# A change to a kernel

A Trainium2 kernel in raw Bass. Each change is traced through the code before it is run; then its result is given, and at the end why.

## The inputs

From the reference program:

~~~python
D_MODEL = 1024
BATCH = 1
SEQ = 256
DEPTH = 2
DEC_BATCH = 8
DEC_SEQ = 1
PAST_LEN = 2048
PAGE_SIZE = 128
N_HEADS = 8
HEAD_K = D_MODEL // N_HEADS
HEAD_V = D_MODEL // N_HEADS
CHUNK = 32
CONV_W = 3
D_FF = 7 * D_MODEL // 2
N_EXPERTS = 8
TOP_K = 2
N_EVEN = (DEPTH + 1) // 2
N_ODD = DEPTH // 2
EPS = 1e-6
kernel_name = "hgrn2_shortconv_moe_hybrid_step"
F32 = jnp.float32
_drawn_inputs = setup_inputs
def setup_inputs(seed: int = 0) -> dict:
    key = jax.random.key(seed)
    ks = jax.random.split(key, 20)
    n = lambda k, s, sc: jax.random.normal(k, s, F32) * sc
    D = D_MODEL
    return {
        "x_prompt": n(ks[0], (BATCH, SEQ, D), 1.0),
        "x_sample": n(ks[1], (DEC_BATCH, DEC_SEQ, D), 1.0),
        "state_hgrn": n(ks[2], (DEC_BATCH, N_EVEN, N_HEADS, HEAD_K, HEAD_V), 0.5),
        "state_conv": n(ks[3], (DEC_BATCH, N_ODD, CONV_W - 1, D), 1.0),
        "norm_mix": 1.0 + n(ks[4], (DEPTH, D), 0.02),
        "norm_ffn": 1.0 + n(ks[5], (DEPTH, D), 0.02),
        "norm_final": 1.0 + n(ks[6], (D,), 0.02),
        "hgrn_w_in": n(ks[7], (N_EVEN, D, 4 * D), D ** -0.5),
        "hgrn_lb": n(ks[8], (DEPTH + 1, D), 0.1),
        "hgrn_g_norm": 1.0 + n(ks[9], (N_EVEN, D), 0.02),
        "hgrn_w_out": n(ks[10], (N_EVEN, D, D), D ** -0.5),
        "conv_w_in": n(ks[11], (N_ODD, D, 3 * D), D ** -0.5),
        "conv_w": n(ks[12], (N_ODD, CONV_W, D), CONV_W ** -0.5),
        "conv_w_out": n(ks[13], (N_ODD, D, D), D ** -0.5),
        "ffn_w1": n(ks[14], (N_EVEN, D, D_FF), D ** -0.5),
        "ffn_w3": n(ks[15], (N_EVEN, D, D_FF), D ** -0.5),
        "ffn_w2": n(ks[16], (N_EVEN, D_FF, D), D_FF ** -0.5),
        "moe_router": n(ks[17], (N_ODD, D, N_EXPERTS), D ** -0.5),
        "moe_w1": n(ks[18], (N_ODD, N_EXPERTS, D, D_FF), D ** -0.5),
        "moe_w3": n(jax.random.fold_in(ks[19], 0), (N_ODD, N_EXPERTS, D, D_FF), D ** -0.5),
        "moe_w2": n(jax.random.fold_in(ks[19], 1), (N_ODD, N_EXPERTS, D_FF, D), D_FF ** -0.5),
    }
def setup_inputs(seed=0):
    import zlib
    import numpy as np
    out = dict(_drawn_inputs(seed))
    spreads = {}
    factors = {}
    for name, (base, spread) in spreads.items():
        noise = np.random.default_rng([zlib.crc32(name.encode()), seed]).standard_normal(out[name].shape)
        drawn = base * np.exp(spread * noise) if base else spread * noise
        out[name] = __import__('jax').numpy.asarray(drawn.astype(out[name].dtype))
    for name, factor in factors.items():
        out[name] = (out[name] * factor).astype(out[name].dtype)
    return out
~~~

## The kernel

This version passes the check below. Parts that the changes do not touch are left out, as marked.

~~~python
from contextlib import ExitStack
import concourse.bass as bass
from concourse import mybir
ALU = mybir.AluOpType
ACT = mybir.ActivationFunctionType
AX = mybir.AxisListType
F32 = mybir.dt.float32
F32R = mybir.dt.float32r
BF16 = mybir.dt.bfloat16
I32 = mybir.dt.int32
P = 128
EPS = 1e-6
RAW = 3
SPLIT = 3
# ... lines 15 to 17 left out
def build(nc, x_prompt, x_sample, state_hgrn, state_conv, norm_mix, norm_ffn, norm_final,
# ... lines 19 to 21 left out
    D = x_prompt.shape[2]
    TP = x_prompt.shape[1]
    B = x_sample.shape[0]
    T = TP + B
    DT = D // P
    BLK = TP // P
    TT = BLK + 1
    CH = 32
    CPB = P // CH
# ... lines 31 to 33 left out
    FB = FF // FW
    E = moe_router.shape[2]
    CW = 4096
    PW = CW // 2
    rows = [P] * BLK + [B]
    C_IN, C_OUT = 0, 8
    C_FFN = C_OUT + 2
    C_CIN = C_FFN + 3 * FB
    C_COUT = C_CIN + 6
    C_MOE = C_COUT + 2
    JOB = 3 * FB
    SLOTS = 3 * P
    IN_ORDER = [2, 0, 4, 3, 1, 5, 6, 7]
    NORMS = ["mix0", "ffn0", "mix1"]
# ... lines 48 to 51 left out
    with ExitStack() as ctx:
        top = [(nc.sbuf_base + 63) // 64 * 64]
        def at(name, shape, dt, offset):
# ... lines 55 to 68 left out
        xT = keep("xT", [P, DT, T])
# ... lines 70 to 74 left out
        ident = keep("ident", [P, P])
        ones = keep("ones", [P, P])
        causal = keep("causal", [P, P])
        before = keep("before", [P, P])
        before_bf = keep("before_bf", [P, P], BF16)
        ones_bf = keep("ones_bf", [P, P], BF16)
        iota = keep("iota", [P, P])
# ... lines 82 to 86 left out
        eps = keep("eps", [P, 1])
# ... lines 88 to 131 left out
        (sq, sr), _ = region(N0, ("sq", [P, DT, T], F32), ("sr", [P, 2, T], F32))
# ... lines 133 to 137 left out
        UE = 2 + TP + 3 * B
        (zc, ue, yc, cg, cgr), o = region(
            R0, ("zc", [P, 2 * DT, T], F32), ("ue", [P, DT, UE], F32),
# ... lines 141 to 146 stand in the diff
        assert o <= xh_at
        (xs, xgh, xgl, xg, hs, hx, hth, htl), o = region(
            R0, ("xs", [P, TT, D], F32), ("xgh", [P, DT, P], F32R), ("xgl", [P, DT, P], F32R),
# ... lines 150 to 152 left out
        (lg, tk, oh1, oh2, sel, sel_bf, wt, iote, base, cnt, flag, idx, pm), o = region(
            o, ("lg", [P, TT, E], F32), ("tk", [P, 14, TT], F32), ("oh1", [P, TT, E], F32),
            ("oh2", [P, TT, E], F32), ("sel", [P, TT, E], F32),
            ("sel_bf", [P, TT, E], BF16), ("wt", [P, TT, E], F32),
            ("iote", [P, E], F32), ("base", [P, E], F32),
            ("cnt", [P, E], F32), ("flag", [P, NS + 8], I32), ("idx", [P, 2, TT], I32), ("pm", [P, TT, P], F32))
# ... lines 159 to 161 left out
        (gffn,), _ = region(W2_AT + 2 * size([P, PW], F32R), ("gffn", [P, D], F32))
# ... lines 163 to 168 left out
        def bufs(q):
            b = q % SPLIT_M
            return (whi[:, b, :], wlo[:, b, :]) if b < SPLIT else (
                whi2[:, b - SPLIT, :], wlo2[:, b - SPLIT, :])
        Q = [ctx.enter_context(nc.psum_tensor(f"Q{i}", [P, 4, 512], F32)) for i in range(2)]
        sems = {}
        def sem(name):
            if name not in sems:
                sems[name] = ctx.enter_context(nc.semaphore(name))
            return sems[name]
        uses = ["x0", "x1", "vec", "in0", "ss_mix0"] + [f"in{c}" for c in range(1, 5)]
# ... lines 180 to 186 stand in the diff
                n, group = n[:-2], int(n[-1])
            place[n] = (group, taken[group])
            taken[group] += 1
# ... lines 190 to 193 left out
        def quad(name):
            return Q[place[name][0]]
# ... lines 196 to 201 left out
        def before_quad(eng, name):
            _, nth = place[name]
            if nth:
                eng.wait_ge(quad_free(name), 2 * nth)
        def let_go(name):
            return quad_free(name)
        raw_loaded = [[sem(f"raw_loaded{i}_{half}") for half in range(2)] for i in range(RAW)]
        hi_done, lo_done, used = sem("hi_done"), sem("lo_done"), sem("pieces_used")
# ... lines 210 to 246 left out
        def _(sp):
# ... lines 248 to 334 left out
            for c in range(2):
                chunk(C_COUT + c, kp(conv_w_out[0])[:, :, FW * c:FW * (c + 1)])
            def expert(w, e, k0, kn):
                tiles = w.shape[2] // P
# ... lines 339 to 345 stand in the diff
                if not isinstance(k, int):
                    rows_in(k, row)
                chunk(n, expert(moe_w1, e, 0, DT)[:, :, 0:FW], 0)
# ... lines 349 to 371 left out
            sp.wait_ge(sem(f"y_rows{BLK}"), 1)
            sp.dma_start(y_sample[:, 0, :], yrows[0:B, BLK, :]).then_inc(sem("stored"), 16)
# ... lines 374 to 376 left out
            sp.wait_ge(sem("prompt_state_out"), 32)
            sp.wait_ge(sem("conv_out"), 48)
        @block.gpsimd
        def _(pool):
            g = nc.gpsimd
            made = sem("pool_made")
            g.memset(ident[:, :], 0.0).then_inc(made, 1)
            g.memset(ones[:, :], 1.0).then_inc(made, 1)
            g.memset(causal[:, :], 1.0).then_inc(made, 1)
            g.memset(before[:, :], 1.0).then_inc(made, 1)
            g.memset(eps[:, :], EPS).then_inc(made, 1)
# ... lines 388 to 390 left out
            g.affine_select(out=ident[:, :], in_=ident[:, :], compare_op=ALU.not_equal, fill=1.0,
                            base=0, pattern=[[-1, P]], channel_multiplier=1).then_inc(made, 1)
            c3 = causal[:, :].rearrange("p (c t) -> p c t", t=CH)
            g.affine_select(out=causal[:, :], in_=causal[:, :], compare_op=ALU.is_ge, fill=0.0,
                            base=0, pattern=[[1, P]], channel_multiplier=-1).then_inc(made, 1)
            g.affine_select(out=before[:, :], in_=before[:, :], compare_op=ALU.is_gt, fill=0.0,
                            base=0, pattern=[[1, P]], channel_multiplier=-1).then_inc(made, 1)
            pool.wait_ge(made, 9)
            g.affine_select(out=c3, in_=c3, compare_op=ALU.is_ge, fill=0.0,
                            base=0, pattern=[[-CH, CPB], [0, CH]], channel_multiplier=1
# ... lines 401 to 463 left out
            spread_values(15)
            pool.wait_ge(sem("xh_out"), 6)
# ... lines 466 to 473 stand in the diff
                        out=xg_rows[:, :],
                        out_offset=bass.IndirectOffsetOnAxis(ap=idx[0:rows[t], choice, t:t + 1], axis=0),
                        in_=xs[0:rows[t], t, :], in_offset=None).then_inc(sem("dispatched"), 16)
# ... lines 477 to 484 left out
        def _(act):
            a = nc.scalar
            emitted = [0]
            def hi(p, slot, half, buf):
                n3 = (p // 2) // RAW + 1 if isinstance(p, int) else None
                if n3 is not None:
                    act.wait_ge(raw_loaded[slot][half], 16 * n3)
                    if p >= SPLIT:
                        act.wait_ge(used, p - SPLIT + 1)
                a.activation(whi[:, buf, :], raw[:, slot, PW * half:PW * (half + 1)],
                             ACT.Copy).then_inc(hi_done, 1)
            def split_to(p):
                while emitted[0] < p:
                    q = emitted[0]
                    hi(q, (q // 2) % RAW, q % 2, q % SPLIT)
                    emitted[0] += 1
            def step(p):
                split_to(p + 1 + AHEAD)
                act.wait_ge(used, p + 1)
            def squares(which, j):
                act.wait_ge(sem("x_ready_" + which), j + 1)
                a.activation(squares_of(which)[0][:, 4 * j:4 * j + 4, :], xT[:, 4 * j:4 * j + 4, :], ACT.Square
                             ).then_inc(sem("squared"), 1)
# ... lines 508 to 513 left out
            def root(which):
                act.wait_ge(sem("squares_summed"), NORMS.index(which) + 1)
                a.activation(rs[:, :], ss_bank(which)[:, 0:T], ACT.Sqrt, bias=eps[:, :],
                             scale=1.0 / D).then_inc(sem("norm_rooted"), 1)
            act.wait_ge(sem("x_turned"), 1)
            a.activation(xT[:, 0:4, :], quad("x0")[:, :, 0:T], ACT.Copy).then_inc(sem("x_ready_mix0"), 1)
            act.wait_ge(sem("x_ready_mix0"), 1)
            act.sem_inc(let_go("x0"), 2)
            split_to(1)
            act.wait_ge(sem("x_turned"), 2)
            a.activation(xT[:, 4:8, :], quad("x1")[:, :, 0:T], ACT.Copy).then_inc(sem("x_ready_mix0"), 1)
            act.wait_ge(sem("x_ready_mix0"), 2)
            act.sem_inc(let_go("x1"), 2)
            act.wait_ge(sem("vec_turned"), 1)
            a.activation(vecs[:, :], quad("vec")[:, 0, 0:NV], ACT.Copy).then_inc(sem("vecs_copied"), 1)
            act.wait_ge(sem("vecs_copied"), 1)
            high_half("mix0", 0)
            a.activation(bufT[:, :, :, :].rearrange("p d b r -> p (d b r)"),
                         quad("vec")[:, 1, 0:2 * B * DT], ACT.Copy).then_inc(sem("vecs_copied"), 1)
# ... lines 533 to 555 left out
                              U[:, NC - 1, :, :]).then_inc(sem("prompt_state_out"), 16)
# ... lines 557 to 569 left out
            def root_o(g, b):
                act.wait_ge(sem("o_summed"), 3 * g + b + 1)
                a.activation(sums_of(oroot, g, b), sums_of(osum, g, b), ACT.Sqrt, bias=eps[:, :],
                             scale=1.0 / P).then_inc(sem("o_rooted"), 1)
# ... lines 574 to 584 left out
            def forget(j):
                act.wait_ge(sem("z_ready"), 2 * j + 1)
                act.wait_ge(sem("lb_ready"), 1)
                for h in range(4 * j, 4 * j + 4):
                    a.activation(z[:, DT + h, :], z[:, DT + h, :], ACT.Identity, bias=lbs[:, 4, h:h + 1],
                                 scale=lbs[:, 5, h:h + 1]).then_inc(sem("f_ready"), 1)
# ... lines 591 to 594 left out
            def keys(j):
                act.wait_ge(sem("f_ready"), 4 * j + 4)
                a.activation(kk[:, 4 * j:4 * j + 4, :], z[:, DT + 4 * j:DT + 4 * j + 4, :], ACT.Identity,
                             bias=ones[:, 0:1], scale=-1.0).then_inc(sem("kk_ready"), 1)
# ... lines 599 to 658 left out
            act.wait_ge(used, 2 * C_OUT + 4)
# ... lines 660 to 667 left out
            def ffn_high(b, w2_used, fh=fh):
                act.wait_ge(sem("fx_ready"), b + 1)
                if w2_used is not None:
                    act.wait_ge(used, w2_used)
                a.activation(fh[:, :, :], fx[:, :, :], ACT.Copy).then_inc(sem("fh_ready"), 1)
            def hi_rel(base, reg):
                n = base // 2
                act.wait_ge(raw_loaded[n % RAW][base % 2], (reg + (n // RAW + 1)) * 16)
                act.wait_ge(used, reg * 6 + (base - SPLIT + 1))
                a.activation(whi[:, base % SPLIT, :],
                             raw[:, n % RAW, PW * (base % 2):PW * (base % 2 + 1)],
                             ACT.Copy).then_inc(hi_done, 1)
# ... lines 680 to 709 left out
            act.dma_start(gffn[:, :], norm_ffn[1:2, :].to_broadcast([P, D])).then_inc(sem("gffn_loaded"), 16)
            split_to(2 * (C_COUT - 1) + 2)
            for j in range(2):
                split_to(2 * C_CIN + 11 + j + AHEAD)
                act.wait_ge(used, 2 * C_CIN + 11 + j)
# ... lines 715 to 725 stand in the diff
            split_to(2 * C_MOE)
            M0 = 2 * C_MOE
            def hi_m(k, q0, q1, reg=None):
                for q in range(q0, q1):
# ... lines 730 to 735 left out
                    act.wait_ge(used, free)
                    a.activation(bufs(q)[0], raw[:, n % RAW, PW * (q % 2):PW * (q % 2 + 1)],
                                 ACT.Copy).then_inc(hi_done, 1)
            def early(q):
                if q < SPLIT:
                    act.wait_ge(used, M0 + q - SPLIT + 1)
                hi_m(0, q, q + 1)
            early(0)
# ... lines 744 to 773 stand in the diff
            act.wait_ge(sem("top_gap"), 1)
            a.activation(tk[:, 4, :], tk[:, 3, :], ACT.Exp).then_inc(sem("top_exp"), 1)
            act.wait_ge(sem("xl_cout"), 2)
            act.dma_start(gfin[:, :], norm_final[None, :].to_broadcast([P, D])).then_inc(sem("gfin_loaded"), 16)
            act.wait_ge(sem("moe_ready"), 1)
            def silu(nth, last):
                act.wait_ge(used, last)
                act.wait_ge(sem("hx_ready"), nth + 1)
                a.activation(hs[:, :], Q[0][:, 0, :], ACT.Silu).then_inc(sem("hs_ready"), 1)
# ... lines 783 to 789 left out
            def body(k, e, row, ahead):
                pk = k * (2 * JOB) + M0
                kb = k * FB
                def high(nth, w2_used):
                    act.wait_ge(sem("h_turned"), nth + 1)
                    act.wait_ge(used, w2_used)
# ... lines 796 to 820 left out
                act.wait_ge(used, last)
# ... lines 822 to 829 left out
            act.sem_inc(sem("all_stored"), 1)
            for t in range(TT):
# ... lines 832 to 836 left out
                a.activation(tk[0:r, 12, t:t + 1], tk[0:r, 12, t:t + 1], ACT.Sqrt, bias=eps[0:r, :],
                             scale=1.0 / D).then_inc(sem("rt_final"), 1)
        @block.vector
        def _(dve):
# ... lines 841 to 843 left out
            def then(ins):
                chained[0] += 1
                ins.then_inc(sem("dve_chain"), 1)
                dve.wait_ge(sem("dve_chain"), chained[0])
            def lo_ins(slot, half, high, low):
                v.tensor_tensor(low, raw[:, slot, PW * half:PW * (half + 1)],
                                high.bitcast(F32), ALU.subtract).then_inc(lo_done, 1)
            def split_to(p):
                while emitted[0] < p:
                    q = emitted[0]
                    dve.wait_ge(hi_done, q + 1)
                    lo_ins((q // 2) % RAW, q % 2, whi[:, q % SPLIT, :], wlo[:, q % SPLIT, :])
                    emitted[0] += 1
            def step(p):
                split_to(p + 1 + AHEAD)
                dve.wait_ge(used, p + 1)
# ... lines 860 to 875 left out
                dve.wait_ge(sem("squared"), 2 * NORMS.index(which) + j + 1)
# ... lines 877 to 880 left out
                                ).then_inc(sem("squares_added"), 1)
# ... lines 882 to 976 left out
                        dve.wait_ge(sem("prompt_state_out"), 16 * g)
# ... lines 978 to 1238 left out
            for c in range(6):
# ... lines 1240 to 1245 left out
                if kind == 0:
                    then(v.tensor_tensor(zcc[:, ds, :], quad(name)[:, :, 0:T], rstd4, ALU.mult))
                    dve.sem_inc(let_go(name), 2)
                    then(v.tensor_tensor(zcc[:, ds, :], zcc[:, ds, :], rstd4, ALU.mult))
                elif kind == 1:
# ... lines 1251 to 1256 left out
                    dve.sem_inc(let_go(name), 2)
# ... lines 1258 to 1272 left out
                    if j == 1:
                        v.tensor_copy(cg[:, :, 0:2], ue[:, :, TP:S0]).then_inc(sem("cg_ready"), 1)
                        v.tensor_copy(cg[:, :, 2:2 + B], ues[:, :, :, 2]).then_inc(sem("cg_ready"), 1)
                else:
                    dve.wait_ge(sem("ycr"), 2 * j + 2)
                    v.tensor_tensor(xn[:, ds, :], zb[:, ds, :], quad(name)[:, :, 0:T], ALU.mult
                                    ).then_inc(sem("by"), 2)
                    dve.wait_ge(sem("by"), 2 * j + 2)
                    dve.sem_inc(let_go(name), 2)
# ... lines 1282 to 1309 stand in the diff
            then(v.tensor_copy(lg[0:B, BLK, :], quad("route")[0:B, 0, BLK * E:TT * E]))
            def bc(t):
# ... lines 1312 to 1317 stand in the diff
                then(v.tensor_reduce(tk[:, 2, :], wt[:, :, :], AX.X, ALU.max))
                then(v.tensor_tensor(oh[:, :, :], wt[:, :, :], bc(tk[:, 2, :]), ALU.is_equal))
                if n == 0:
                    then(v.scalar_tensor_tensor(out=lg[:, :, :], in0=oh[:, :, :], scalar=-3e38,
                                                in1=lg[:, :, :], op0=ALU.mult, op1=ALU.add))
# ... lines 1323 to 1342 stand in the diff
                                ALU.subtract).then_inc(sem("xgl_ready"), 1)
            dve.wait_ge(sem("rank_mm"), 1)
            rk = quad("route")[:, 0, 0:TT * E].rearrange("p (t e) -> p t e", e=E)
            then(v.scalar_tensor_tensor(out=tk[:, 13, :], in0=rk[:, :, 0], scalar=1.0, in1=sel[:, :, 0],
                                        op0=ALU.add, op1=ALU.mult))
# ... lines 1348 to 1369 stand in the diff
            dve.sem_inc(sem("top_gap"), 1)
            for c in (1, 2):
                then(v.tensor_scalar(flag[:, c * E:(c + 1) * E], cnt[:, :], float(P * c), None,
                                     ALU.is_gt))
            then(v.tensor_reduce(tk[:, 2, 0:1], cnt[:, :], AX.X, ALU.max))
            then(v.tensor_scalar(flag[:, NS:NS + 1], tk[:, 2, 0:1], float(P), None, ALU.is_gt))
            dve.sem_inc(sem("hx_ready"), 1)
            dve.sem_inc(sem("y_copied"), 1)
            dve.sem_inc(sem("y_stored"), 16)
            dve.sem_inc(sem("flags"), 1)
            dve.wait_ge(sem("xs_ready"), TT)
            dve.sem_inc(sem("moe_ready"), 1)
            for q in range(3, AHEAD_M):
                early(q)
            dve.wait_ge(sem("top_exp"), 1)
            then(v.tensor_scalar(tk[:, 5, :], tk[:, 4, :], 1.0, None, ALU.add))
            then(v.reciprocal(tk[:, 6, :], tk[:, 5, :]))
            then(v.tensor_tensor(tk[:, 7, :], tk[:, 4, :], tk[:, 6, :], ALU.mult))
            M0 = 2 * C_MOE
            def lo_m(k, q0, q1, reg=None):
                for q in range(q0, q1):
                    w = k * (2 * JOB) + (M0 + q + 1)
                    dve.wait_ge(hi_done, w if reg is None else w + reg * 6)
                    lo_ins((q // 2) % RAW, q % 2, *bufs(q))
            def mul(nth, last):
                dve.wait_ge(used, last)
# ... lines 1396 to 1404 left out
            def body(k, e, row, ahead):
                pk = k * (2 * JOB) + M0
                kb = k * FB
                def low(nth):
                    dve.wait_ge(sem("hth_ready"), nth + 1)
                    v.tensor_tensor(htl[:, :, :].rearrange("p a s -> p (a s)"), Q[0][:, 2, :],
                                    hth[:, :, :].rearrange("p a s -> p (a s)").bitcast(F32),
                                    ALU.subtract).then_inc(sem("htl_ready"), 1)
# ... lines 1413 to 1435 left out
            dve.wait_ge(sem("xr_ready"), 2 * TT)
            dve.wait_ge(sem("gfin_loaded"), 16)
            for t in range(TT):
# ... lines 1439 to 1446 left out
                dve.sem_inc(sem("combined"), 1)
# ... lines 1448 to 1455 left out
        def _(pe):
            t_ = nc.tensor
# ... lines 1458 to 1474 left out
            def sum_squares(which):
                before_quad(pe, "ss_" + which)
                pe.wait_ge(sem("squares_added"), 2 * NORMS.index(which) + 2)
# ... lines 1478 to 1481 left out
                mm.then_inc(sem("squares_summed"), 1)
            def three(out, w, lo, wslice, xhi, xlo, start, stop, **kw):
# ... lines 1484 to 1501 stand in the diff
                    for k in range(4):
                        kt = 4 * half + k
                        c = k * FW + j * P
# ... lines 1505 to 1510 stand in the diff
                return quad(f"rec{g}")
            def scores(g):
# ... lines 1513 to 1580 left out
            def read_state(h):
# ... lines 1582 to 1586 left out
                for b in range(B):
                    m, j = b // 4, b % 4
                    mm = t_.matmul(rec(g)[CH * j:CH * j + 2, 3, P * (h % 4):P * (h % 4 + 1)],
                                   qs[:, h, b, 1 - m:3 - m], st_of(h)[:, b, :], start=(m == 0), stop=(m == 1),
                                   skip_group_check=True)
# ... lines 1592 to 1698 left out
            def up(q, base, reg):
                for half in range(2):
# ... lines 1701 to 1704 left out
                    else:
                        pe.wait_ge(lo_done, reg * 6 + (p + 1))
                    norm = "ffn0" if reg is None and q == 0 and half == 1 else None
                    project_half(p % SPLIT, half, (QA, QB)[q], norm).then_inc(used, 1)
            def down(base, b, reg, fh=fh, fl=fl):
                pe.wait_ge(lo_done, base + 2 if reg is None else reg * 6 + (base + 2))
                pe.wait_ge(sem("fl_ready"), b + 1)
                for j in range(2):
# ... lines 1713 to 1721 left out
                    else:
                        mm.then_inc(used, 2)
# ... lines 1724 to 1743 left out
            def last_down(base):
                pe.wait_ge(sem("fl_ready"), FB)
                for half in range(2):
                    pe.wait_ge(lo_done, base + half + 1)
                    for j in range(2):
                        pe.wait_ge(sem("x_added"), 2 * FB - 1 + j)
                        for d in range(4):
                            for k in range(2 * half, 2 * half + 2):
                                c = (k % 2) * D + (4 * j + d) * P
                                mm = three((QA, QB)[j][:, d, 0:T], whi, wlo,
                                           (slice(None), (base + half) % SPLIT, slice(c, c + P)),
                                           fh_last[:, k, :], fl_last[:, k, :], k == 0, k == 3)
                        if j == 0 and half == 1:
# ... lines 1757 to 1787 stand in the diff
                        out = quad("xt")[0:r, t, P * d:P * (d + 1)] if j else \
                            quad("route")[0:r, 1 + t, P * d:P * (d + 1)]
# ... lines 1790 to 1796 stand in the diff
                out = quad("route")[:, 0, E * u:E * (u + 1)]
                for s in range(min(u, TT)):
                    r = rows[s]
                    mm = t_.matmul(out, ones_bf[0:r, :], sel_bf[0:r, s, :], start=(s == 0),
                                   stop=(u == TT and s == TT - 1))
                if u < TT:
# ... lines 1803 to 1826 stand in the diff
                        w = slice(FW * c, FW * (c + 1))
                        out = Q[0][:, bank, :]
                        t_.matmul(out, xgh[:, kt, :], high[:, w], start=(kt == 0), stop=False)
                        t_.matmul(out, xgh[:, kt, :], low[:, w], start=False, stop=False)
                        mm = t_.matmul(out, xgl[:, kt, :], high[:, w], start=False,
                                       stop=(kt == DT - 1))
                    mm.then_inc(used, 1)
            def turn_rows(k):
                pe.wait_ge(sem("xg_loaded"), k * 16)
                for d in range(DT):
                    mm = t_.transpose(Q[1][:, 2 + d // 4, P * (d % 4):P * (d % 4 + 1)],
                                      xg[:, P * d:P * (d + 1)], ident[:, :])
                mm.then_inc(sem("xg_turned"), 1)
# ... lines 1840 to 1852 stand in the diff
                    for c in range(4):
                        mm = t_.transpose(Q[0][:, 2, P * c:P * (c + 1)], hx[:, P * c:P * (c + 1)],
                                          ident[:, :])
                    mm.then_inc(sem("h_turned"), 1)
                def down_m(nth, q, reg, begin, last):
                    pe.wait_ge(sem("htl_ready"), nth + 1)
                    for half in range(2):
# ... lines 1860 to 1871 left out
                        mm.then_inc(used, 1)
# ... lines 1873 to 1889 left out
                up_m(1, k, q + 2, None)
                if ahead:
                    turn_rows(k + 1)
# ... lines 1893 to 1899 stand in the diff
                    down_m(kb + (FB - 1), q + 10, None, False, True)
                else:
# ... lines 1902 to 1925 left out
~~~

## The check

Each version is built for the chip and then run in the instruction-level simulator with its race detector on. The run must end, and the outputs must be finite and agree with the reference within bounds. A version can fail by a data race, a semaphore race, a deadlock, NaN or inf, wrong values, a read of memory that it has not written, or a refusal by the build. The simulator fills memory that was never written with NaN and refuses most reads of bytes that still belong to an earlier tile.

## Change 1, to the kernel above

~~~diff
--- before.py
+++ after.py
@@ -141,6 +141,7 @@
             ("yc", [P, DT, UE - 2], F32), ("cg", [P, DT, 2 + B], F32), ("cgr", [2 + B, D], F32))
         assert o <= N0
         conv_end = o
+        sqx = sq
         (xr,), o = region(xh_at, ("xr", [P, TT, D], F32))
         assert o <= xh_at + 2 * size([P, DT, T], F32)
         (ybuf, gfin), o = region(xn_at, ("ybuf", [P, D], F32), ("gfin", [P, D], F32))
@@ -180,7 +181,7 @@
         uses += ["rec0@0", "in5@1", "in6@1", "in7@1", "rec1@0", "out00@1", "out01@1",
                  "out10@0", "out11@1", "up0@0", "ss_ffn0@1", "up1@1"]
         uses += ["cin0", "ss_mix1"] + [f"cin{c}" for c in range(1, 6)]
-        uses += ["cg@1", "cout0", "cout1", "route", "xt"]
+        uses += ["cg@0", "cout0@0", "cout1", "route", "xt"]
         place, taken, group = {}, [0, 0], 0
         for n in uses:
             if "@" in n:
@@ -339,7 +340,7 @@
                 return w[0].rearrange("e (k p) n -> p (e k) n", p=P)[:, bass.ds(e * tiles + k0, kn), :]
             def rows_in(k, row):
                 sp.wait_ge(sem("dispatched"), 2 * TT * 16)
-                sp.wait_ge(sem("xg_turned"), k)
+                sp.wait_ge(sem("xg_turned"), k + 1)
                 sp.dma_start(xg[:, :], xg_rows[bass.ds(row, P), :]).then_inc(sem("xg_loaded"), 16)
             def head(k, e, row):
                 n = k * JOB + C_MOE
@@ -466,8 +467,15 @@
             pool.wait_ge(sem("xl_out"), 6)
             g.memset(zeros[:, :], 0.0).then_inc(sem("zeros_made"), 1)
             pool.wait_ge(sem("zero_filled"), 32 * (FB - 1))
+            pool.wait_ge(sem("gffn_loaded"), 16)
+            for t in range(TT):
+                r = rows[t]
+                pool.wait_ge(sem("xr_ready"), t + 1)
+                g.tensor_tensor(xs[0:r, t, 0:512], xr[0:r, t, 0:512], gffn[0:r, 0:512], ALU.mult
+                                ).then_inc(sem("xs_gained"), 1)
             pool.wait_ge(sem("idx_ready"), 1)
             for t in range(TT):
+                pool.wait_ge(sem("xs_low"), t + 1)
                 pool.wait_ge(sem("xs_ready"), t + 1)
                 for choice in range(2):
                     g.indirect_dma_start(
@@ -715,11 +723,12 @@
                 act.wait_ge(sem("by"), 2 * j + 2)
                 a.activation(xh[:, 4 * j:4 * j + 4, :], xn[:, 4 * j:4 * j + 4, :], ACT.Copy
                              ).then_inc(sem("xh_cout"), 1)
-            act.wait_ge(sem("cg_turned"), 1)
-            a.activation(cgr[:, :].rearrange("r (j n) -> r j n", j=2), quad("cg")[0:2 + B, 0:2, :],
-                         ACT.Copy).then_inc(sem("cg_rows"), 1)
-            act.wait_ge(sem("cg_rows"), 1)
-            act.sem_inc(let_go("cg"), 2)
+                if j == 0:
+                    act.wait_ge(sem("cg_turned"), 1)
+                    a.activation(cgr[:, :].rearrange("r (j n) -> r j n", j=2), quad("cg")[0:2 + B, 0:2, :],
+                                 ACT.Copy).then_inc(sem("cg_rows"), 1)
+                    act.wait_ge(sem("cg_rows"), 1)
+                    act.sem_inc(let_go("cg"), 2)
             act.dma_start(conv_prompt[0, 0], cgr[0:2, :]).then_inc(sem("conv_out"), 16)
             act.dma_start(conv_sample[:, 0, 1, :], cgr[2:2 + B, :]).then_inc(sem("conv_out"), 16)
             act.dma_start(conv_sample[:, 0, 0, :], state_conv[:, 0, 1, :]).then_inc(sem("conv_out"), 16)
@@ -744,30 +753,46 @@
             def row_half(t, j):
                 r = rows[t]
                 return (quad("route")[0:r, 1 + t, :] if j == 0 else quad("xt")[0:r, t, :])
-            act.wait_ge(sem("rt_cleared"), 1)
-            for j in range(2):
+            def row_squares(j):
+                act.wait_ge(sem("x_ready_ffn1"), 4 * j + 1)
+                a.activation(sqx[:, 4 * j:4 * j + 4, :], xT[:, 4 * j:4 * j + 4, :], ACT.Square
+                             ).then_inc(sem("squared"), 1)
+            def rows_out(j):
                 act.wait_ge(sem("xt_turned"), j + 1)
                 for t in range(TT):
-                    r = rows[t]
-                    a.activation(xs[0:r, t, 512 * j:512 * (j + 1)], row_half(t, j), ACT.Square,
-                                 accum_out=tk[0:r, 9 + j, t:t + 1]).then_inc(sem("row_squares"), 1)
-                if j == 0:
-                    early(1)
-            act.wait_ge(sem("ss_rows"), 1)
-            a.activation(tk[:, 10, :], tk[:, 9, :], ACT.Sqrt, bias=eps[:, :], scale=1.0 / D
-                         ).then_inc(sem("rt_ffn1"), 1)
-            act.wait_ge(used, 2 * C_COUT + 4)
-            for t in range(TT):
-                for j in range(2):
+                    if j == 1:
+                        act.wait_ge(sem("xs_ready"), t + 1)
                     a.activation(xr[0:rows[t], t, 512 * j:512 * (j + 1)], row_half(t, j), ACT.Copy
                                  ).then_inc(sem("xr_ready"), 1)
+            act.wait_ge(sem("rt_cleared"), 1)
+            row_squares(0)
+            early(1)
+            row_squares(1)
+            act.wait_ge(used, 2 * C_COUT + 4)
+            rows_out(0)
+            act.wait_ge(sem("squares_summed"), len(NORMS) + 1)
+            for r, ts in ((P, slice(0, BLK)), (B, slice(BLK, TT))):
+                a.activation(tk[0:r, 10, ts], quad("xt")[0:r, 3, ts], ACT.Sqrt, bias=eps[0:r, :], scale=1.0 / D
+                             ).then_inc(sem("rt_ffn1"), 1)
+            act.wait_ge(sem("rstd_ready"), 1)
+            for t in range(TT):
+                r = rows[t]
+                act.wait_ge(sem("xs_gained"), t + 1)
+                a.activation(xs[0:r, t, 0:512], xs[0:r, t, 0:512], ACT.Copy, scale=tk[0:r, 11, t:t + 1]
+                             ).then_inc(sem("xs_low"), 1)
             early(2)
+            def gathered_half(half):
+                act.wait_ge(sem("xg_turned"), half + 1)
+                a.activation(xgh[:, 4 * half:4 * half + 4, :].rearrange("p d s -> p (d s)"),
+                             Q[0][:, 2 + half, :], ACT.Copy).then_inc(sem("xgh_ready"), 1)
             def gathered(k):
-                act.wait_ge(sem("xg_turned"), k + 1)
+                act.wait_ge(sem("xg_turned"), k + 2)
                 act.wait_ge(used, k * (2 * JOB) + (M0 - 4))
                 a.activation(xgh[:, :, :].rearrange("p (j d) s -> p j (d s)", j=2), Q[1][:, 2:4, :],
                              ACT.Copy).then_inc(sem("xgh_ready"), 1)
-            gathered(0)
+            gathered_half(0)
+            gathered_half(1)
+            rows_out(1)
             act.wait_ge(sem("conv_out"), 48)
             for q in range(SPLIT, AHEAD_M):
                 early(q)
@@ -1282,28 +1307,39 @@
                     if j == 0:
                         step(p + 2)
                     low_cout(j)
-            for c in range(2):
-                if c == 0:
-                    step(2 * C_COUT)
-                    step(2 * C_COUT + 1)
+            step(2 * C_COUT)
+            step(2 * C_COUT + 1)
+            then(v.tensor_tensor(xT[:, 0:4, :], xT[:, 0:4, :], quad("cout0")[:, :, 0:T], ALU.add))
+            dve.sem_inc(let_go("cout0"), 2)
+            dve.sem_inc(sem("x_ready_ffn1"), 1)
+            dve.wait_ge(hi_done, 2 * C_MOE + 1)
+            lo_ins(0, 0, *bufs(0))
+            dve.wait_ge(sem("conv_out"), 48)
+            dve.wait_ge(sem("prompt_state_out"), 32)
+            v.memset(tk[:, 9:11, :], 0.5).then_inc(sem("rt_cleared"), 1)
+            then(v.memset(lg[:, :, :], 0.0))
+            then(v.tensor_scalar(iote[:, :], iota[:, 0:E], -1.0, float(E), ALU.mult, ALU.add))
+            then(v.tensor_scalar(base[:, :], iota[:, 0:E], float(SLOTS), None, ALU.mult))
+            then(v.tensor_copy(before_bf[:, :], before[:, :]))
+            then(v.tensor_copy(ones_bf[:, :], ones[:, :]))
+            def add_row_squares(j):
+                dve.wait_ge(sem("squared"), 2 * len(NORMS) + j + 1)
+                n = 4 * j
+                then(v.tensor_tensor(sqx[:, n:n + 2, :], sqx[:, n:n + 2, :], sqx[:, n + 2:n + 4, :], ALU.add))
+                v.tensor_tensor(sqx[:, n, :], sqx[:, n, :], sqx[:, n + 1, :], ALU.add
+                                ).then_inc(sem("squares_added"), 1)
+            add_row_squares(0)
+            split_to(2 * C_MOE)
+            for d in range(4):
+                if d < 3:
+                    dve.wait_ge(sem("cout1_group"), d + 1)
                 else:
-                    split_to(2 * C_MOE)
                     dve.wait_ge(used, 2 * C_COUT + 4)
-                then(v.tensor_tensor(xT[:, 4 * c:4 * c + 4, :], xT[:, 4 * c:4 * c + 4, :],
-                                     quad(f"cout{c}")[:, :, 0:T], ALU.add))
-                dve.sem_inc(let_go(f"cout{c}"), 2)
-                dve.sem_inc(sem("x_ready_ffn1"), 1)
-                if c == 0:
-                    dve.wait_ge(hi_done, 2 * C_MOE + 1)
-                    lo_ins(0, 0, *bufs(0))
-                    dve.wait_ge(sem("conv_out"), 48)
-                    dve.wait_ge(sem("prompt_state_out"), 32)
-                    v.memset(tk[:, 9:11, :], 0.5).then_inc(sem("rt_cleared"), 1)
-                    then(v.memset(lg[:, :, :], 0.0))
-                    then(v.tensor_scalar(iote[:, :], iota[:, 0:E], -1.0, float(E), ALU.mult, ALU.add))
-                    then(v.tensor_scalar(base[:, :], iota[:, 0:E], float(SLOTS), None, ALU.mult))
-                    then(v.tensor_copy(before_bf[:, :], before[:, :]))
-                    then(v.tensor_copy(ones_bf[:, :], ones[:, :]))
+                v.tensor_tensor(xT[:, 4 + d, :], xT[:, 4 + d, :], quad("cout1")[:, d, 0:T], ALU.add
+                                ).then_inc(sem("x_ready_ffn1"), 1)
+            dve.wait_ge(sem("x_ready_ffn1"), 5)
+            dve.sem_inc(let_go("cout1"), 2)
+            add_row_squares(1)
             dve.wait_ge(sem("lg_mm"), 1)
             then(v.tensor_copy(lg[:, 0:BLK, :], quad("route")[:, 0, 0:BLK * E].rearrange(
                 "p (t e) -> p t e", e=E)))
@@ -1312,6 +1348,10 @@
                 return t.unsqueeze(2).to_broadcast([P, TT, E])
             iob = iote[:, :].unsqueeze(1).to_broadcast([P, TT, E])
             for n, oh in ((0, oh1), (1, oh2)):
+                if n == 1:
+                    dve.wait_ge(sem("rt_ffn1"), 2)
+                    then(v.reciprocal(tk[:, 11, :], tk[:, 10, :]))
+                    dve.sem_inc(sem("rstd_ready"), 1)
                 then(v.tensor_reduce(tk[:, n, :], lg[:, :, :], AX.X, ALU.max))
                 then(v.tensor_tensor(wt[:, :, :], lg[:, :, :], bc(tk[:, n, :]), ALU.is_equal))
                 then(v.tensor_tensor(wt[:, :, :], wt[:, :, :], iob, ALU.mult))
@@ -1323,20 +1363,22 @@
             then(v.tensor_tensor(sel[:, :, :], oh1[:, :, :], oh2[:, :, :], ALU.add))
             then(v.tensor_copy(sel_bf[:, :, :], sel[:, :, :]))
             dve.sem_inc(sem("sel_ready"), 1)
-            dve.wait_ge(sem("row_squares"), 2 * TT)
-            then(v.tensor_tensor(tk[:, 9, :], tk[:, 9, :], tk[:, 10, :], ALU.add))
-            dve.sem_inc(sem("ss_rows"), 1)
             def early(q):
                 dve.wait_ge(hi_done, 2 * C_MOE + q + 1)
                 lo_ins((q // 2) % RAW, q % 2, *bufs(q))
             def dispatch(t):
                 r = rows[t]
-                dve.wait_ge(sem("xr_ready"), 2 * t + 2)
-                v.scalar_tensor_tensor(out=xs[0:r, t, :], in0=xr[0:r, t, :],
-                                       scalar=tk[0:r, 11, t:t + 1], in1=gffn[0:r, :],
+                v.scalar_tensor_tensor(out=xs[0:r, t, 512:D], in0=quad("xt")[0:r, t, :],
+                                       scalar=tk[0:r, 11, t:t + 1], in1=gffn[0:r, 512:D],
                                        op0=ALU.mult, op1=ALU.mult).then_inc(sem("xs_ready"), 1)
+            def gathered_half(half):
+                dve.wait_ge(sem("xgh_ready"), half + 1)
+                v.tensor_tensor(xgl[:, 4 * half:4 * half + 4, :].rearrange("p d s -> p (d s)"),
+                                Q[0][:, 2 + half, :],
+                                xgh[:, 4 * half:4 * half + 4, :].rearrange("p d s -> p (d s)").bitcast(F32),
+                                ALU.subtract).then_inc(sem("xgl_ready"), 1)
             def gathered(k):
-                dve.wait_ge(sem("xgh_ready"), k + 1)
+                dve.wait_ge(sem("xgh_ready"), k + 2)
                 v.tensor_tensor(xgl[:, :, :].rearrange("p (j d) s -> p j (d s)", j=2),
                                 Q[1][:, 2:4, :],
                                 xgh[:, :, :].rearrange("p (j d) s -> p j (d s)", j=2).bitcast(F32),
@@ -1348,22 +1390,22 @@
             for t in range(TT):
                 v.tensor_scalar(pm[:, t, :], iota[:, :], 1.0, tk[:, 13, t:t + 1], ALU.add, ALU.is_equal
                                 ).then_inc(sem("pm_ready"), 1)
-            dve.wait_ge(sem("rt_ffn1"), 1)
-            then(v.reciprocal(tk[:, 11, :], tk[:, 10, :]))
+            then(v.tensor_tensor(lg[:, :, :], rk, base[:, :].unsqueeze(1).to_broadcast([P, TT, E]),
+                                 ALU.add))
+            then(v.tensor_copy(cnt[:, :], quad("route")[:, 0, TT * E:(TT + 1) * E]))
+            dve.sem_inc(sem("ranks_read"), 1)
             dve.wait_ge(sem("gffn_loaded"), 16)
+            dve.wait_ge(sem("xt_turned"), 2)
             for t in range(TT):
                 dispatch(t)
-            then(v.tensor_tensor(lg[:, :, :], rk, base[:, :].unsqueeze(1).to_broadcast([P, TT, E]),
-                                 ALU.add))
+            early(1)
+            gathered_half(0)
             for choice, oh in ((0, oh1), (1, oh2)):
                 then(v.tensor_tensor(wt[:, :, :], lg[:, :, :], oh[:, :, :], ALU.mult))
                 then(v.tensor_reduce(tk[:, 7 + choice, :], wt[:, :, :], AX.X, ALU.add))
                 then(v.tensor_copy(idx[:, choice, :], tk[:, 7 + choice, :]))
             dve.sem_inc(sem("idx_ready"), 1)
-            then(v.tensor_copy(cnt[:, :], quad("route")[:, 0, TT * E:(TT + 1) * E]))
-            dve.sem_inc(sem("ranks_read"), 1)
-            early(1)
-            gathered(0)
+            gathered_half(1)
             early(2)
             then(v.tensor_tensor(tk[:, 3, :], tk[:, 1, :], tk[:, 0, :], ALU.subtract))
             then(v.tensor_tensor(tk[:, 3, :], tk[:, 3, :], tk[:, 11, :], ALU.mult))
@@ -1484,18 +1526,18 @@
                 t_.matmul(out, w[wslice], xhi, start=start, stop=False, **kw)
                 t_.matmul(out, w[wslice], xlo, start=False, stop=False, **kw)
                 return t_.matmul(out, lo[wslice], xhi, start=False, stop=stop, **kw)
-            def project(n, name, ready, norm=None, between=None, per_half=1, at=2):
+            def project(n, name, ready, norm=None, between=None, per_half=1, at=2, groups=None):
                 before_quad(pe, name)
                 for half in range(2):
                     p = 2 * n + half
                     pe.wait_ge(lo_done, p + 1)
                     if ready:
                         pe.wait_ge(sem(ready), (half + 1) * per_half)
-                    mm = project_half(p % SPLIT, half, quad(name), norm if half else None, at)
+                    mm = project_half(p % SPLIT, half, quad(name), norm if half else None, at, groups if half else None)
                     mm.then_inc(used, 1)
                     if half == 0 and between:
                         between()
-            def project_half(buf, half, q, norm=None, at=2):
+            def project_half(buf, half, q, norm=None, at=2, groups=None):
                 for j in range(4):
                     if j == at and norm:
                         sum_squares(norm)
@@ -1505,6 +1547,8 @@
                         mm = three(q[:, j, 0:T], whi, wlo,
                                    (slice(None), buf, slice(c, c + P)), xh[:, kt, :], xl[:, kt, :],
                                    kt == 0, kt == DT - 1)
+                    if groups and j < 3:
+                        mm.then_inc(sem(groups), 1)
                 return mm
             zq, zf, zv = z[:, 0:DT, :], z[:, DT:2 * DT, :], z[:, 2 * DT:3 * DT, :]
             def rec(g):
@@ -1757,31 +1801,43 @@
                             mm.then_inc(sem("w2_half"), 1)
                     mm.then_inc(used, 1)
             last_down(P0 + 4 + 6 * (FB - 1))
+            def turn_cg():
+                pe.wait_ge(sem("cg_ready"), 2)
+                before_quad(pe, "cg")
+                for d in range(DT):
+                    mm = t_.transpose(quad("cg")[0:2 + B, d // 4, P * (d % 4):P * (d % 4 + 1)],
+                                      cg[:, d, :], ident[:, :])
+                mm.then_inc(sem("cg_turned"), 1)
             for c in range(6):
                 if c == 0:
                     project(C_CIN, "cin0", "xl_mix1", "mix1", per_half=4)
                 else:
-                    project(C_CIN + c, f"cin{c}", None)
-            pe.wait_ge(sem("cg_ready"), 2)
-            before_quad(pe, "cg")
-            for d in range(DT):
-                mm = t_.transpose(quad("cg")[0:2 + B, d // 4, P * (d % 4):P * (d % 4 + 1)],
-                                  cg[:, d, :], ident[:, :])
-            mm.then_inc(sem("cg_turned"), 1)
+                    project(C_CIN + c, f"cin{c}", None, between=turn_cg if c == 5 else None)
+            def sum_rows():
+                pe.wait_ge(sem("squares_added"), 2 * len(NORMS) + 2)
+                for j in range(2):
+                    for t in range(TT):
+                        r = rows[t]
+                        mm = t_.matmul(quad("xt")[0:r, 3, t:t + 1], sqx[:, 4 * j, P * t:P * t + r], ones[:, 0:1],
+                                       start=(j == 0 and t == 0), stop=(j == 1), skip_group_check=True)
+                mm.then_inc(sem("squares_summed"), 1)
             def route(j):
                 pe.wait_ge(sem("x_ready_ffn1"), j + 1)
                 before_quad(pe, "xt" if j else "route")
                 if j == 0:
                     pe.wait_ge(sem("router_scaled"), 1)
-                for t in range(TT):
-                    r = rows[t]
-                    for d in range(4 * j, 4 * j + 4):
+                for d in range(4 * j, 4 * j + 4):
+                    if j == 1:
+                        pe.wait_ge(sem("x_ready_ffn1"), d - 2)
+                    for t in range(TT):
+                        r = rows[t]
                         mm = t_.matmul(quad("route")[0:r, 0, E * t:E * (t + 1)],
                                        xT[:, d, P * t:P * t + r], router[:, d, :],
                                        start=(t == 0 and d == 0),
                                        stop=(t == TT - 1 and d == DT - 1), skip_group_check=True)
                 if j == 1:
                     mm.then_inc(sem("lg_mm"), 1)
+                    sum_rows()
                 for t in range(TT):
                     r = rows[t]
                     for d in range(4):
@@ -1790,7 +1846,7 @@
                         mm = t_.transpose(out, xT[:, 4 * j + d, P * t:P * t + r], ident[:, :])
                 mm.then_inc(sem("xt_turned"), 1)
             project(C_COUT, "cout0", "xl_cout")
-            project(C_COUT + 1, "cout1", None, between=lambda: route(0))
+            project(C_COUT + 1, "cout1", None, between=lambda: route(0), groups="cout1_group")
             route(1)
             pe.wait_ge(sem("sel_ready"), 1)
             for u in range(TT + 1):
@@ -1803,24 +1859,26 @@
                     r = rows[u]
                     mm = t_.matmul(out, before_bf[0:r, :], sel_bf[0:r, u, :], start=(u == 0), stop=True)
             mm.then_inc(sem("rank_mm"), 1)
-            pe.wait_ge(sem("pm_ready"), TT)
-            pe.wait_ge(sem("xr_ready"), 2 * TT)
             M0 = 2 * C_MOE
-            for t in range(TT):
-                r = rows[t]
-                pe.wait_ge(sem("xs_ready"), t + 1)
-                for d in range(DT):
-                    mm = t_.matmul(Q[1][:, 2 + d // 4, P * (d % 4):P * (d % 4 + 1)],
-                                   xs[0:r, t, P * d:P * (d + 1)], pm[0:r, t, :],
-                                   start=(t == 0 and d % 4 == 0), stop=(t == TT - 1),
-                                   skip_group_check=True)
-            mm.then_inc(sem("xg_turned"), 1)
+            for half in range(2):
+                for t in range(TT):
+                    r = rows[t]
+                    pe.wait_ge(sem("pm_ready"), t + 1)
+                    pe.wait_ge(sem("xs_ready") if half else sem("xs_low"), t + 1)
+                    for d in range(4 * half, 4 * half + 4):
+                        mm = t_.matmul(Q[0][:, 2 + half, P * (d % 4):P * (d % 4 + 1)],
+                                       xs[0:r, t, P * d:P * (d + 1)], pm[0:r, t, :],
+                                       start=(t == 0 and d % 4 == 0), stop=(t == TT - 1),
+                                       skip_group_check=True)
+                mm.then_inc(sem("xg_turned"), 1)
             def piece(k, q, reg):
                 w = k * (2 * JOB) + (M0 + q + 1)
                 pe.wait_ge(lo_done, w if reg is None else w + reg * 6)
-            def up_m(bank, k, q, reg):
+            def up_m(bank, k, q, reg, first=False):
                 for half in range(2):
                     piece(k, q + half, reg)
+                    if first:
+                        pe.wait_ge(sem("xgl_ready"), half + 1)
                     high, low = bufs(q + half)
                     for c in range(4):
                         kt = 4 * half + c
@@ -1840,13 +1898,15 @@
             def head(k, e, row):
                 if not isinstance(k, int):
                     turn_rows(k)
+                    pe.wait_ge(sem("xgl_ready"), k + 2)
                 else:
                     pe.wait_ge(sem("ranks_read"), 1)
-                pe.wait_ge(sem("xgl_ready"), k + 1)
-                up_m(0, k, 0, None)
+                up_m(0, k, 0, None, isinstance(k, int))
                 if isinstance(k, int):
                     pe.wait_ge(sem("moe_ready"), 1)
                 up_m(1, k, 2, None)
+                if isinstance(k, int):
+                    pe.wait_ge(sem("xr_ready"), 2 * TT)
             def body(k, e, row, ahead):
                 def turn(nth):
                     pe.wait_ge(sem("hx_ready"), nth + 2)
@@ -1893,7 +1953,7 @@
                 down_m(kb + (FB - 2), q + 4, None, False, False)
                 if ahead:
                     pe.wait_ge(sem("hs_ready"), kb + FB)
-                    pe.wait_ge(sem("xgl_ready"), k + 2)
+                    pe.wait_ge(sem("xgl_ready"), k + 3)
                     up_m(0, k, q + 6, None)
                     turn(kb + (FB - 1))
                     up_m(1, k, q + 8, None)
~~~

### Trace

1. The diff, in order.
- `sqx = sq` names the SBUF bytes at N0 again.
- `uses`: `cg` and `cout0` are pinned to PSUM group 0.
- `rows_in` waits `xg_turned` at k+1.
- Pool multiplies `xr` low columns by `gffn` into `xs[:, t, 0:512]` (`xs_gained`) and waits `xs_low` before the scatter.
- ACT copies `cg` inside the `j == 0` trip, squares `xT` into `sqx`, copies rows through `rows_out`, takes the root from PSUM, scales `xs` and gathers in halves.
- DVE adds `cout1` bank by bank, sums squares, takes the reciprocal inside the top-2 loop, dispatches the high columns from PSUM and signals `ranks_read` earlier.
- PE counts `cout1_group`, moves `turn_cg` into `cin5`, adds `sum_rows`, reorders `route`, and gathers in two halves into `Q[0]` banks 2 and 3.
- `xgl_ready` counts shift by one.

2. Does `turn_cg` wait on its own projection? It runs between the halves of `cin5` and calls `before_quad(pe, "cg")`, which waits for every earlier tenant of group 0. If `cin5` sat in group 0, its release would come only after its second half, which is behind `turn_cg`: a hang. The rule for names without "@" stands in left-out lines 190 to 193. The printed lines need `cout1` opposite `route` (route(0) runs inside `cout1`), so names alternate there. For `cin1` to `cin5` the group depends on whether `ss_mix1` takes a turn. If it takes none, `cin0` is 0, `cin1` 1, `cin2` 0, `cin3` 1, `cin4` 0, `cin5` 1. The old explicit `cg@1` would be redundant if `cin5` were 0, and fits `cin5` on 1. The printed lines do not prove a cycle; this remains the main uncertainty.

3. `cg` release with `cin5` in group 1. ACT in trip j=0 waits `used` at 2*C_CIN+11, which is `cin5` half 0, then `by` 2, then `cg_turned`, and adds 2 to group 0. `cout0`, next in group 0, waits for that. The second half of `cin5` needs piece 2*C_CIN+11, already split by `split_to(2 * (C_COUT - 1) + 2)`. DVE's `by` 2 belongs to the j=0 part. No cycle on those lines. `cgr` is read by DMA after `cg_rows`.

4. `cout1` in pieces. In half 1, after j = 0, 1, 2, `mm.then_inc(sem(groups), 1)` fires, and j=3 raises `used` to 2*C_COUT+4. DVE d=0 waits 1 and reads bank 0 while PE writes bank 1; d=3 waits `used`. The Trainium skill's PSUM page counts a collision by bank and quadrant, so these banks differ. `x_ready_ffn1` goes 1, then 2 to 5. `row_squares(1)` waits 5. `route(1)` waits 2, then the release of `cout1`, then d-2 = 2, 3, 4, 5 for d = 4 to 7. Consistent.

5. Sum of squares. `squared` stood at 6, so ACT makes 7 and 8 and DVE waits 7 and 8. The adds leave sums in `sqx[:, 0]` and `sqx[:, 4]`, which are exactly the slices `4 * j` that PE reads after `squares_added` 8. ACT waits `squares_summed` at 4. In `quad("xt")` bank 3, the first matmul starts on 128 partitions and clears the bank's bits; t=1 (column 1) and t=2 (8 rows) find clear bits and overwrite; j=1 accumulates. Transposes go to banks 0, 1, 2, so no later start clears bank 3. ACT reads columns 0:2 on 128 rows and column 2 on 8 rows, all written; the rest of `tk[:, 10]` holds 0.5 from the memset, ordered by `rt_cleared`. The reciprocal is finite.

6. Can `row_squares(0)` and DVE block each other? DVE adds 1 to `x_ready_ffn1` and raises `rt_cleared` before waiting `squared` 7. ACT needs just those plus `early(0)`, which waits `used` 2*C_COUT+2. ACT then does `early(1)` at `used` 2*C_COUT+3, which is `cout1` half 0, not held by DVE. It closes.

7. Who uses the bytes of `sqx`? `assert o <= N0` keeps the conv tensors below. Positions of `W2_AT` and `zeros` are left out, so an overlap cannot be tested from the printed lines.

8. `xs` and `xr`. `rows_out(0)` follows `used` 2*C_COUT+4, so `xh` and `xl` under `xr` are finished. Pool waits `xr_ready` 1, 2, 3 and `gffn_loaded`, then ACT waits `xs_gained` t+1 and `rstd_ready`. DVE raises `rstd_ready` at n=1 after `rt_ffn1` 2, so `tk[:, 11]` exists. Scatter waits `xs_low` and `xs_ready`. Pool's operands are all SBUF, as the engine requires.

9. The gather in `Q[0]`. Bank 2 held `route` row t=1 and bank 3 row t=2. PE half 0 waits `xs_low`, raised by ACT after all of `rows_out(0)` on the same queue; the Trainium skill's TensorE page gives ScalarE a strict FIFO. Rank results are in bank 0, untouched. DVE reads bank 2 after `xgh_ready` 1, while ACT may read bank 3 and PE write bank 3 only before `xg_turned` 2. No shared bank.

10. Does `xt` get read by two engines at once? DVE dispatch t reads bank t, and ACT `rows_out(1)` reads bank t after `xs_ready` t+1. For t=0 ACT reads bank 0 while DVE is in bank 1. `head` then waits `xr_ready` 6 before `body` can reuse `Q[1]`.

11. Counts. After the two halves `xg_turned`, `xgh_ready` and `xgl_ready` are 2. At k=1, `rows_in` waits 2; `turn_rows(1)` makes 3, `gathered(1)` waits 3, DVE waits `xgh_ready` 3, PE waits `xgl_ready` k+2 = 3. The ahead case waits k+3 after `gathered(k+1)`. All agree.

12. Early `ranks_read`. Before it DVE copies `rk` plus `base` into `lg` and the counts into `cnt`; the later index work reads only `lg`. So `up_m(0)` may overwrite bank 0. `early(3)` on ACT follows `gathered_half(1)`, which follows every pool and DVE read of `gffn`.

13. Orders on ACT: `xs_low`, `early(2)`, both gathers, `rows_out(1)`. PE half 1 needs `xs_ready` 3, which DVE gives after `xt_turned` 2 without needing anything later from ACT. No loop.

14. Weighing: no certain fault stands. The riskiest new access is `turn_cg` inside `cin5`, closed by `"cg@0"` if `cin5` is in group 1, as the old pin suggests; behind it is the reuse of `sq`. A pass is forecast, with a hang as the alternative.

Verdict before the run: it passes the check (chance of passing: 73 in 100).

### Result

The version passed the check. It also gave the right result on a Trainium2 chip.

## Why change 1 passed

A near version failed with a data race:

~~~text
PsumBankConflict: PSUM bank conflict (core 0): DVE READ(Q1) and the earlier Activation READ(Q1) both use PSUM bank 4, partitions 0-31, and nothing orders them: the earlier instruction is Activation instruction #198 and engine DVE is only synchronized with Activation instructions through #194.
Prior Instruction I-1365 : ACT Activation wait:S[xt_turned]>=2 out=[dt.float32@xr_116_set+512:[[3072, 128], [1, 512]]] in=[dt.float32@Q1_set:[[2048, 128], [1, 512]], 0, 1, 0] func=ActivationFunctionType.Copy  update:S[xr_ready]++1
[cut]
~~~

From that version to this one:

~~~diff
--- before.py
+++ after.py
@@ -761,4 +761,6 @@
                 act.wait_ge(sem("xt_turned"), j + 1)
                 for t in range(TT):
+                    if j == 1:
+                        act.wait_ge(sem("xs_ready"), t + 1)
                     a.activation(xr[0:rows[t], t, 512 * j:512 * (j + 1)], row_half(t, j), ACT.Copy
                                  ).then_inc(sem("xr_ready"), 1)
@@ -779,5 +781,4 @@
                 a.activation(xs[0:r, t, 0:512], xs[0:r, t, 0:512], ACT.Copy, scale=tk[0:r, 11, t:t + 1]
                              ).then_inc(sem("xs_low"), 1)
-            rows_out(1)
             early(2)
             def gathered_half(half):
@@ -792,4 +793,5 @@
             gathered_half(0)
             gathered_half(1)
+            rows_out(1)
             act.wait_ge(sem("conv_out"), 48)
             for q in range(SPLIT, AHEAD_M):
@@ -1419,5 +1421,4 @@
             dve.sem_inc(sem("flags"), 1)
             dve.wait_ge(sem("xs_ready"), TT)
-            dve.wait_ge(sem("xr_ready"), 2 * TT)
             dve.sem_inc(sem("moe_ready"), 1)
             for q in range(3, AHEAD_M):
@@ -1905,4 +1906,6 @@
                     pe.wait_ge(sem("moe_ready"), 1)
                 up_m(1, k, 2, None)
+                if isinstance(k, int):
+                    pe.wait_ge(sem("xr_ready"), 2 * TT)
             def body(k, e, row, ahead):
                 def turn(nth):
~~~

The easiest place to break is `quad("xt")`, which two engines read. DVE's `dispatch` takes columns 512 to D straight from `quad("xt")[0:r, t, :]`, and ACT's `rows_out(1)` copies the same bank through `row_half(t, 1)`.

The deciding rule comes from the message and agrees with the Trainium skill's PSUM page: two engines on one bank and quadrant must be ordered, even when both only read.

In the near version `rows_out(1)` stood before `early(2)` and waited only for `xt_turned` 2, the value DVE also waits for. I-1365 is that copy for t=0: input Q1 from its first bank, output `xr` at 512, wait `xt_turned` 2. The DVE read is not named; it is likely `dispatch(0)`. The near version's `xr_ready` wait before `moe_ready` comes after the dispatches, so it orders nothing for them.

Here ACT waits `xs_ready` t+1, which `dispatch(t)` raises on completion. The new place orders it too: `gathered_half(1)` waits `xg_turned` 2, which PE raises only after waiting `xs_ready` 1, 2 and 3. Either ordering alone seems enough; not run separately. PE's wait on `xr_ready` 6 then holds `body` until ACT has finished with Q1.

The trace in hindsight. The forecast was right. Step 10 decided it by quoting the `xs_ready` t+1 wait.

Step 10 is false in "For t=0 ACT reads bank 0 while DVE is in bank 1": `rows_out(1)` follows `gathered_half(1)`, whose `xg_turned` 2 needs `xs_ready` 3, so all three dispatches are done by then.

Step 14 looked for the risk in `turn_cg`, a judgement that the run does not settle; the near version broke on the shared `xt` bank.

Steps 2, 3, 7 and 12 rest partly on left-out lines: the default groups, `AHEAD`, the layout at N0, and the buffers near `gffn`. The pass settles that `cin5` does not block `turn_cg`, and that reusing `sq` met no reported race or wrong value in the run.

To carry over. When a change lets a second engine read PSUM directly instead of an SBUF copy, list every other engine's reads of that bank and find the semaphore that orders each pair; a shared wait on the producer does not order two readers.
